# A change to a kernel

A Trainium2 kernel in Tile. Each change is traced through the code before it is run; then its result is given, and at the end why.

## The inputs

From the reference program:

~~~python
D_MODEL = 1024
BATCH = 1
SEQ = 1024
DEPTH = 2
N_MIXERS = 2
CONV_EXPAND = 2
CONV_WIDTH = D_MODEL * CONV_EXPAND
CONV_K = 3
HEAD_DIM = 64
HEADS_PER_GROUP = D_MODEL // HEAD_DIM
DILATED_GROUPS = ((128, 1), (512, 4), (2048, 16))
N_GROUPS = len(DILATED_GROUPS)
ATTN_WIDTH = HEADS_PER_GROUP * HEAD_DIM
QKV_COLS = N_GROUPS * 3 * ATTN_WIDTH
BLOCK = 128
N_BUCKETS = 32
MAX_DISTANCE = 2048
EPS = 1e-6
N_CONV_LAYERS = (DEPTH + 1) // 2
N_ATTN_LAYERS = DEPTH // 2
kernel_name = "hybrid_shortconv_dilated_attn_trunk"
_drawn_inputs = setup_inputs
def setup_inputs(seed: int = 0) -> dict:
    key = jax.random.key(seed)
    ks = jax.random.split(key, 12)
    f32 = jnp.float32
    nc, na = N_CONV_LAYERS, N_ATTN_LAYERS
    x = jax.random.normal(ks[0], (BATCH, SEQ, D_MODEL), f32)
    conv_norm = 1.0 + 0.1 * jax.random.normal(ks[1], (nc, D_MODEL), f32)
    conv_w_in = jax.random.normal(ks[2], (nc, D_MODEL, 4 * CONV_WIDTH), f32) * D_MODEL ** -0.5
    conv_w = jax.random.normal(ks[3], (nc, CONV_K, CONV_WIDTH), f32) * CONV_K ** -0.5
    conv_w_out = jax.random.normal(ks[4], (nc, CONV_WIDTH, D_MODEL), f32) * CONV_WIDTH ** -0.5
    attn_norm = 1.0 + 0.1 * jax.random.normal(ks[5], (na, D_MODEL), f32)
    attn_w_in = jax.random.normal(ks[6], (na, D_MODEL, QKV_COLS + ATTN_WIDTH), f32) * D_MODEL ** -0.5
    attn_q_gain = 1.0 + 0.1 * jax.random.normal(ks[7], (na, N_GROUPS, HEAD_DIM), f32)
    attn_k_gain = 1.0 + 0.1 * jax.random.normal(ks[8], (na, N_GROUPS, HEAD_DIM), f32)
    attn_w_out = jax.random.normal(ks[9], (na, ATTN_WIDTH, D_MODEL), f32) * ATTN_WIDTH ** -0.5
    rel_bias = 0.5 * jax.random.normal(ks[10], (N_BUCKETS, N_GROUPS * HEADS_PER_GROUP), f32)
    return {"x": x, "conv_norm": conv_norm, "conv_w_in": conv_w_in, "conv_w": conv_w,
            "conv_w_out": conv_w_out, "attn_norm": attn_norm, "attn_w_in": attn_w_in,
            "attn_q_gain": attn_q_gain, "attn_k_gain": attn_k_gain, "attn_w_out": attn_w_out,
            "rel_bias": rel_bias}
def setup_inputs(seed=0):
    import zlib
    import numpy as np
    out = dict(_drawn_inputs(seed))
    spreads = {}
    factors = {'attn_norm': 4.017, 'attn_q_gain': 8.0, 'attn_k_gain': 8.0}
    for name, (base, spread) in spreads.items():
        noise = np.random.default_rng([zlib.crc32(name.encode()), seed]).standard_normal(out[name].shape)
        drawn = base * np.exp(spread * noise) if base else spread * noise
        out[name] = __import__('jax').numpy.asarray(drawn.astype(out[name].dtype))
    for name, factor in factors.items():
        out[name] = (out[name] * factor).astype(out[name].dtype)
    return out
~~~

## The kernel

This version passes the check below. Parts that the changes do not touch are left out, as marked.

~~~python
import math
from contextlib import ExitStack
import numpy as np
import concourse.bass as bass
import concourse.tile as tile
from concourse import mybir
from concourse._compat import with_exitstack
F32 = mybir.dt.float32
F32R = mybir.dt.float32r
I32 = mybir.dt.int32
AF = mybir.ActivationFunctionType
OP = mybir.AluOpType
AX = mybir.AxisListType
PSUM = bass.MemoryType.PSUM
DRAM = bass.MemoryType.DRAM
P = 128
D = 1024
S = 1024
KT = D // P
HALF = 512
E = 2048
NE = E // P
H = 16
HP = H // 2
G = 3
EPS = 1e-6
NEG = -1.0e30
@with_exitstack
def trunk(ctx: ExitStack, tc: tile.TileContext, a, out):
    nc = tc.nc
    consts = ctx.enter_context(tc.tile_pool(name="consts", bufs=1))
    dram = ctx.enter_context(tc.tile_pool(name="dram", bufs=1, space=DRAM))
    bigp = ctx.enter_context(tc.tile_pool(name="bigp", bufs=1))
    wp = ctx.enter_context(tc.tile_pool(name="wp", bufs=4))
    def const(name, shape):
        t = consts.tile(shape, F32, name=name)
        nc.gpsimd.dma_start(t, a[name])
        return t
    def load_w(src, n=1024):
        lo = wp.tile([P, 1024], F32R, name="wlo", tag="wlo", bufs=3)[:, :n]
        hi = wp.tile([P, 1024], F32R, name="whi", tag="whi", bufs=3)[:, :n]
        raw = wp.tile([P, 1024], F32, name="wraw", tag="wraw", bufs=2)[:, :n]
        nc.sync.dma_start(raw, src)
        nc.scalar.activation(hi, raw, AF.Copy)
        nc.vector.tensor_tensor(lo, raw, hi.bitcast(F32), op=OP.subtract)
        return hi, lo
    def rsqrt(pool, src, n, name, y=None):
        if y is None:
            y = pool.tile([P, n], F32, name=name, tag=name)
        t = pool.tile([P, n], F32, name=name + "t", tag=name + "t")
        nc.vector.tensor_scalar(y.bitcast(I32), src.bitcast(I32), -0.5, 1597463007.0, op0=OP.mult, op1=OP.add)
        for _ in range(3):
            nc.vector.tensor_tensor(t, y, y, op=OP.mult)
            nc.vector.scalar_tensor_tensor(t, t, -0.5, src, op0=OP.mult, op1=OP.mult)
            nc.vector.scalar_tensor_tensor(y, t, 1.5, y, op0=OP.add, op1=OP.mult)
        return y
    g1 = const("conv_norm", [P, KT])
    ident = const("ident", [P, P])
    ones = consts.tile([P, 1], F32, name="ones")
    nc.gpsimd.memset(ones, 1.0)
    ms2 = consts.tile([P, 24], F32, name="ms2")
    sqacc = consts.tile([P, S], F32, name="sqacc")
    def mean_square(pool, acc, ps, n, view):
        for j in range(n):
            nc.tensor.matmul(ps[:, j:j + 1], view(acc, j), ones, start=True, stop=True)
    bigs = ExitStack()
    big = bigs.enter_context(tc.tile_pool(name="big", bufs=1))
    h = big.tile([P, KT, 2, S], F32R, name="h", tag="big")
    y32 = bigp.tile([P, NE, S], F32, name="y32", tag="big")
    x1d = dram.tile([KT, P, S], F32, name="x1d")
    vecd = dram.tile([G, H, 512], F32, name="vecd")
    sk0 = dram.tile([H, P * 385], F32, name="sk0")
    sk1 = dram.tile([H, P * 385], F32, name="sk1")
    sk2 = dram.tile([H, P * 257], F32, name="sk2")
    szd = dram.tile([HP, P, S], F32, name="szd")
    yd = dram.tile([HP, P, S], F32, name="yd")
    od = dram.tile([HP, S, 2, 132], F32, name="od")
    with tc.tile_pool(name="rp", bufs=1) as rp, tc.tile_pool(name="cps", bufs=7, space=PSUM) as cps, \
            tc.tile_pool(name="cst", bufs=1, space=PSUM) as cst:
        R = rp.tile([P, S], F32, name="R")
        R2 = rp.tile([P, S], F32, name="R2")
        with tc.tile_pool(name="xp", bufs=8) as xp:
            for hf in range(2):
                cs = slice(hf * HALF, hf * HALF + HALF)
                for kt in range(KT):
                    xt = xp.tile([P, HALF], F32, name="xt", tag="xt")
                    (nc.sync if kt % 2 else nc.scalar).dma_start(xt, a["x"][hf, kt])
                    hi, lo = h[:, kt, 0, cs], h[:, kt, 1, cs]
                    nc.scalar.activation(hi, xt, AF.Copy, scale=g1[:, kt:kt + 1])
                    nc.vector.scalar_tensor_tensor(lo, xt, g1[:, kt:kt + 1], hi.bitcast(F32), op0=OP.mult,
                                                   op1=OP.subtract)
                    if kt == 0:
                        nc.scalar.activation(sqacc[:, cs], xt, AF.Square)
                    else:
                        sq = xp.tile([P, HALF], F32, name="sq", tag="sq", bufs=2)
                        nc.scalar.activation(sq, xt, AF.Square)
                        nc.gpsimd.tensor_tensor(sqacc[:, cs], sqacc[:, cs], sq, op=OP.add)
                ps = cst.tile([P, HALF], F32, name="st", tag="st")
                mean_square(xp, sqacc, ps, 4, lambda t, j: t[:, hf * HALF + j * P:hf * HALF + (j + 1) * P])
                ms = xp.tile([P, 4], F32, name="ms", tag="ms")
                nc.vector.tensor_scalar(ms, ps[:, :4], 1.0 / D, EPS, op0=OP.mult, op1=OP.add)
                rt = rsqrt(xp, ms, 4, "rt")
                pb = cst.tile([P, HALF], F32, name="st", tag="st")
                for j in range(4):
                    nc.tensor.transpose(pb[:, j * P:(j + 1) * P], rt[:, j:j + 1].to_broadcast([P, P]), ident)
                nc.scalar.activation(R[:, cs], pb, AF.Copy)
                nc.scalar.activation(R2[:, cs], R[:, cs], AF.Square)
        cw = const("conv_w", [P, NE, 3])
        g2 = const("attn_norm", [P, KT])
        def tables(vp, v):
            if v == 0:
                nc.gpsimd.dma_start(rel[:32], a["rel_bias"])
                nc.gpsimd.memset(rel[32:33], NEG)
            oh = vp.tile([33, 512], F32, name="oh", tag="oh", bufs=1)
            nc.gpsimd.dma_start(oh, a["onehot"][v])
            pv = cst.tile([P, HALF], F32, name="st", tag="st")
            nc.tensor.matmul(pv[:H], rel[:, v * H:(v + 1) * H], oh, start=True, stop=True)
            vs = vp.tile([H, 512], F32, name="vs", tag="vs", bufs=1)
            nc.scalar.activation(vs, pv[:H], AF.Copy)
            nc.gpsimd.dma_start(vecd[v], vs)
        def skew(v, h0):
            sk, w = ((sk0, 384), (sk1, 384), (sk2, 256))[v]
            nc.gpsimd.dma_start(sk[h0:h0 + 4].rearrange("h (i m) -> i h m", m=w + 1)[:, :, :w],
                                vecd[v, h0:h0 + 4][None, :, :w].to_broadcast([P, 4, w]))
        with tc.tile_pool(name="cp", bufs=2) as cp:
            rel = cp.tile([33, G * H], F32, name="rel", tag="rel", bufs=1)
            for e in range(NE):
                if e == 1:
                    for v in range(G):
                        tables(cp, v)
                elif 2 <= e < 14:
                    skew((e - 2) // 4, 4 * ((e - 2) % 4))
                vb = cp.tile([P, 2 + S], F32, name="vb", tag="vb")
                nc.gpsimd.memset(vb[:, 0:2], 0.0)
                us, sz, pB = {}, {}, {}
                W = {}
                def unit(k, hf):
                    cs = slice(hf * HALF, hf * HALF + HALF)
                    if k not in W:
                        W[k] = load_w(a["conv_w_in"][e, k])
                    whi, wlo = W[k]
                    ps = cps.tile([P, HALF], F32, name="pp", tag="pp")
                    for kt in range(KT):
                        ws = slice(kt * P, kt * P + P)
                        nc.tensor.matmul(ps, whi[:, ws], h[:, kt, 0, cs], start=(kt == 0), stop=False)
                        nc.tensor.matmul(ps, whi[:, ws], h[:, kt, 1, cs], start=False, stop=False)
                        nc.tensor.matmul(ps, wlo[:, ws], h[:, kt, 0, cs], start=False, stop=(kt == KT - 1))
                    if k == 0:
                        us[hf] = cp.tile([P, HALF], F32, name="us", tag="us")
                        nc.vector.tensor_tensor(us[hf], ps, R2[:, cs], op=OP.mult)
                    elif k == 1:
                        nc.vector.tensor_tensor(vb[:, 2 + hf * HALF:2 + hf * HALF + HALF], ps, us[hf], op=OP.mult)
                    elif k == 2:
                        zs = cp.tile([P, HALF], F32, name="zs", tag="zs")
                        nc.vector.tensor_tensor(zs, ps, R[:, cs], op=OP.mult)
                        sz[hf] = cp.tile([P, HALF], F32, name="sz", tag="sz")
                        nc.scalar.activation(sz[hf], zs, AF.Silu)
                        nc.gpsimd.tensor_tensor(sz[hf], sz[hf], R[:, cs], op=OP.mult)
                    else:
                        t = cp.tile([P, HALF], F32, name="t", tag="t")
                        o = hf * HALF
                        nc.scalar.activation(t, vb[:, o:o + HALF], AF.Copy, scale=cw[:, e, 0:1])
                        nc.vector.scalar_tensor_tensor(t, vb[:, o + 1:o + 1 + HALF], cw[:, e, 1:2], t, op0=OP.mult,
                                                       op1=OP.add)
                        nc.vector.scalar_tensor_tensor(t, vb[:, o + 2:o + 2 + HALF], cw[:, e, 2:3], t, op0=OP.mult,
                                                       op1=OP.add)
                        nc.vector.tensor_tensor(t, ps, t, op=OP.mult)
                        nc.gpsimd.tensor_tensor(y32[:, e, cs], t, sz[hf], op=OP.mult)
                if e == 0:
                    order = [(k, hf) for ks in ((0, 1), (2, 3)) for hf in range(2) for k in ks]
                else:
                    order = [(k, hf) for k in range(4) for hf in range(2)]
                for k, hf in order:
                    unit(k, hf)
    yhl = big.tile([P, NE, 2, HALF], F32R, name="yhl", tag="big")
    with tc.tile_pool(name="ops", bufs=7, space=PSUM) as ops, tc.tile_pool(name="op", bufs=3) as op, \
            tc.tile_pool(name="x1p", bufs=10) as x1p:
        x1t = {}
        h1 = None
        def split(hf):
            cs = slice(hf * HALF, hf * HALF + HALF)
            for kt in range(NE):
                hi, lo = yhl[:, kt, 0], yhl[:, kt, 1]
                nc.scalar.activation(hi, y32[:, kt, cs], AF.Copy)
                nc.vector.tensor_tensor(lo, y32[:, kt, cs], hi.bitcast(F32), op=OP.subtract)
        def make_h1(hf, dt):
            cs = slice(hf * HALF, hf * HALF + HALF)
            hi, lo = h1[:, dt, 0, cs], h1[:, dt, 1, cs]
            nc.scalar.activation(hi, x1t[hf, dt], AF.Copy, scale=g2[:, dt:dt + 1])
            nc.vector.scalar_tensor_tensor(lo, x1t[hf, dt], g2[:, dt:dt + 1], hi.bitcast(F32), op0=OP.mult,
                                           op1=OP.subtract)
        for hf in range(2):
            cs = slice(hf * HALF, hf * HALF + HALF)
            split(hf)
            if hf == 1:
                h1 = bigp.tile([P, KT, 2, S], F32R, name="h1", tag="big")
                for dt in range(KT):
                    make_h1(0, dt)
            for dt in range(KT):
                xt = op.tile([P, HALF], F32, name="xr", tag="xr")
                nc.gpsimd.dma_start(xt, a["x"][hf, dt])
                ps = ops.tile([P, HALF], F32, name="pp", tag="pp")
# ... lines 203 to 210 left out
                x1 = x1p.tile([P, HALF], F32, name="x1", tag="x1")
# ... lines 212 to 216 left out
                else:
                    sq = op.tile([P, HALF], F32, name="sq", tag="sq", bufs=2)
# ... lines 219 to 224 left out
    gain = const("gain", [P, G, 2])
    nc.vector.tensor_scalar(gain[:, :, 0:1], gain[:, :, 0:1], 0.125, None, op0=OP.mult)
    rtok = consts.tile([P, 24], F32, name="rtok")
    er2 = consts.tile([P, 32], F32, name="er2")
    with tc.tile_pool(name="pp", bufs=3, space=PSUM) as pp, tc.tile_pool(name="sp", bufs=2, space=PSUM) as sp, \
            tc.tile_pool(name="ptp", bufs=1, space=PSUM) as ptp, tc.tile_pool(name="opp", bufs=2, space=PSUM) as opp, \
            tc.tile_pool(name="ap", bufs=2) as ap, tc.tile_pool(name="sm", bufs=2) as sm, \
            tc.manual_schedule(engines={mybir.EngineType.PE}):
        def temp(shape):
            t = ap.tile(shape, F32, name="tmp", tag="tmp", bufs=4)
            return t
        def raw_tile():
            t = ap.tile([P, HALF], F32, name="raw", tag="raw", bufs=4)
            return t
        def qk_tile(dt):
            t = ap.tile([P, S], dt, name="qk", tag="qk", bufs=10)
            return t
        R1 = sqacc
        def stats():
            ps = pp.tile([P, HALF], F32, name="pp", tag="pp")
            for g in range(G):
                mean_square(sm, sqacc, ps[:, 8 * g:], 8, lambda t, j: blk(t, g, j))
            nc.vector.tensor_scalar(ms2, ps[:, :24], 1.0 / D, EPS, op0=OP.mult, op1=OP.add)
            rsqrt(sm, ms2, 24, "rt", rtok)
            for hf in range(2):
                pb = pp.tile([P, HALF], F32, name="pp", tag="pp")
                for j in range(4):
                    b = hf * 4 + j
                    nc.tensor.transpose(pb[:, j * P:(j + 1) * P], rtok[:, b:b + 1].to_broadcast([P, P]), ident)
                nc.scalar.activation(R1[:, hf * HALF:(hf + 1) * HALF], pb, AF.Copy)
                pb2 = pp.tile([P, HALF], F32, name="pp", tag="pp")
                for j in range(4):
                    b = hf * 4 + j
                    nc.tensor.transpose(pb2[:, j * P:(j + 1) * P], ms2[:, b:b + 1].to_broadcast([P, P]), ident)
                mt = temp([P, HALF])
                nc.vector.transpose(mt.rearrange("p (c q) -> p c q", q=32), pb2.rearrange("p (c q) -> p c q", q=32))
                nc.vector.tensor_scalar(er2[:, hf * 16:(hf + 1) * 16],
                                        mt.rearrange("p (c q) -> p c q", q=32)[:, :, 0], EPS, None, op0=OP.mult)
        def blk(t, g, b):
            if g == 0:
                return t[:, b * P:(b + 1) * P]
            if g == 1:
                return t.rearrange("p (n s c) -> p c n s", n=2, c=4)[:, b // 2, b % 2]
            return t.rearrange("p (i r) -> p r i", r=8)[:, b]
        items = []
        marks = {}
        def item(load=None):
            it = {"load": load, "thunks": [], "w": None}
            items.append(it)
            return it
        def project(it, load, hfs, done):
            it = item(load) if it is None else it
            def kt_step(hf, kt):
                cs = slice(hf * HALF, hf * HALF + HALF)
                whi, wlo = it["w"]
                if kt == 0:
                    it["ps"] = pp.tile([P, HALF], F32, name="pp", tag="pp")
                ps = it["ps"]
                ws = slice(kt * P, kt * P + P)
                nc.tensor.matmul(ps, whi[:, ws], h1[:, kt, 0, cs], start=(kt == 0), stop=False)
                nc.tensor.matmul(ps, whi[:, ws], h1[:, kt, 1, cs], start=False, stop=False)
                nc.tensor.matmul(ps, wlo[:, ws], h1[:, kt, 0, cs], start=False, stop=(kt == KT - 1))
                if kt == KT - 1:
                    done(hf, ps)
            for hf in hfs:
                for kt in range(KT):
                    it["thunks"].append((0.645, lambda hf=hf, kt=kt: kt_step(hf, kt)))
        def proj_z(hp):
            def done(hf, ps):
                cs = slice(hf * HALF, hf * HALF + HALF)
                zs = temp([P, HALF])
                nc.vector.tensor_tensor(zs, ps, R1[:, cs], op=OP.mult)
                nc.scalar.activation(zs, zs, AF.Silu)
                nc.gpsimd.dma_start(szd[hp, :, cs], zs)
            project(None, lambda: load_w(a["wz"][hp]), (0, 1), done)
        QK = {}
        def proj_qk(hp, g):
            u = {}
            def done(which):
                def f(hf, ps):
                    if "st" not in u:
                        u["st"] = sm.tile([P, 2, 32], F32, name="st", tag="st")
                    raw = raw_tile()
                    u[which, hf] = raw
                    nc.scalar.activation(raw, ps, AF.Copy, scale=gain[:, g, which:which + 1])
                    sq = temp([P, HALF])
                    nc.scalar.activation(sq, ps, AF.Square)
                    nc.vector.tensor_reduce(out=u["st"][:, which, hf * 16:(hf + 1) * 16],
                                            in_=sq.rearrange("p (c q) -> p c q", q=32), op=OP.add, axis=AX.X,
                                            apply_transpose=True)
                return f
            for which in range(2):
                project(None, lambda which=which: load_w(a["wqk"][hp, g, which]), (0, 1), done(which))
            def norm():
                pst = pp.tile([P, HALF], F32, name="pp", tag="pp")
                nc.tensor.matmul(pst[:, :64], swap, u["st"].rearrange("p w c -> p (w c)"), start=True, stop=True)
                ag = sm.tile([P, 2, 32], F32, name="ag", tag="ag")
                nc.vector.scalar_tensor_tensor(ag, pst[:, :64].rearrange("p (w c) -> p w c", w=2), 1.0 / 64,
                                               er2[:, None, :].to_broadcast([P, 2, 32]), op0=OP.mult, op1=OP.add)
                ri = rsqrt(sm, ag.rearrange("p w c -> p (w c)"), 64, "ri")
                if g == 2:
                    t = [qk_tile(F32), qk_tile(F32)]
                else:
                    t = [qk_tile(F32R) for _ in range(5)]
                    q0, q1, ql, k0, k1 = t
                    q0f, q1f, k0f, k1f = (x.bitcast(F32) for x in (q0, q1, k0, k1))
                QK[hp, g] = t
                lo, up = slice(0, 64), slice(64, 128)
                for which in range(2):
                    for hf in range(2):
                        cs = slice(hf * HALF, hf * HALF + HALF)
                        raw = u[which, hf]
                        rb = temp([P, HALF])
                        nc.vector.transpose(rb.rearrange("p (c q) -> p c q", q=32),
                                            ri[:, which * 32 + hf * 16:which * 32 + (hf + 1) * 16, None]
                                            .to_broadcast([P, 16, 32]))
                        if g == 2:
                            nc.gpsimd.tensor_tensor(t[which][:, cs], raw, rb, op=OP.mult)
                            continue
                        nc.gpsimd.tensor_tensor(raw, raw, rb, op=OP.mult)
                        if which == 0:
                            nc.scalar.activation(q0[lo, cs], raw[lo], AF.Copy)
                            nc.scalar.activation(q0[up, cs], raw[lo], AF.Copy)
                            nc.scalar.activation(q1[lo, cs], raw[up], AF.Copy)
                            nc.scalar.activation(q1[up, cs], raw[up], AF.Copy)
                            nc.vector.tensor_tensor(ql[lo, cs], raw[lo], q0f[lo, cs], op=OP.subtract)
                            nc.vector.tensor_tensor(ql[up, cs], raw[up], q1f[up, cs], op=OP.subtract)
                        else:
                            nc.scalar.activation(k0[lo, cs], raw[lo], AF.Copy)
                            nc.scalar.activation(k1[up, cs], raw[up], AF.Copy)
                            nc.vector.tensor_tensor(k0[up, cs], raw[lo], k0f[lo, cs], op=OP.subtract)
                            nc.vector.tensor_tensor(k1[lo, cs], raw[up], k1f[up, cs], op=OP.subtract)
            return norm
        VS = {}
        def proj_v(quad, g):
            it = item(lambda: (load_w(a["wv"][quad, g, 0]), load_w(a["wv"][quad, g, 1])))
            wide = {}
            def step(b, kt):
                if (quad, g) not in VS:
                    VS[quad, g] = ap.tile([P, 8, 256], F32, name="V", tag="V")
                V = VS[quad, g]
                if b % 2 == 0 and kt == 0:
                    wide["ps"] = pp.tile([P, 2, 256], F32, name="pp", tag="pp")
                ps = wide["ps"][:, b % 2]
                whi, wlo = it["w"][kt // 4]
                ws = slice((kt % 4) * 256, (kt % 4) * 256 + 256)
                hs, hl = blk(h1[:, kt, 0], g, b), blk(h1[:, kt, 1], g, b)
                nc.tensor.matmul(ps, hs, whi[:, ws], start=(kt == 0), stop=False)
                nc.tensor.matmul(ps, hs, wlo[:, ws], start=False, stop=False)
                nc.tensor.matmul(ps, hl, whi[:, ws], start=False, stop=(kt == KT - 1))
                if kt == KT - 1 and b % 2:
                    for j in (b - 1, b):
                        nc.scalar.activation(V[:, j], wide["ps"][:, j % 2], AF.Copy,
                                             scale=rtok[:, 8 * g + j:8 * g + j + 1])
            for b in range(8):
                for kt in range(KT):
                    it["thunks"].append((0.325, lambda b=b, kt=kt: step(b, kt)))
        flip = [0]
        def copy(dst, src):
            flip[0] += 1
            if flip[0] % 2:
                nc.vector.tensor_copy(dst, src)
            else:
                nc.scalar.activation(dst, src, AF.Copy)
        def attention(hp, g):
# ... lines 390 to 392 left out
            def begin():
# ... lines 394 to 396 left out
                for s in range(2):
                    b0 = ap.tile([P, 256], F32, name="bt", tag="bt", bufs=4)
# ... lines 399 to 402 left out
                if g == 2:
                    u["or"] = ap.tile([P, 8, 2, 132], F32, name="or", tag="or", bufs=1)
                    nc.gpsimd.dma_start(u["or"], od[hp].rearrange("(i r) g e -> i r g e", r=8))
                    u["sz"] = ap.tile([P, S], F32, name="sz", tag="sz")
                    nc.gpsimd.dma_start(u["sz"], szd[hp])
                u["nl"] = sm.tile([P, 8, 4], F32, name="nl", tag="nl", bufs=3)
            def nml(j, s):
                return u["nl"][:, j, s:s + 1], u["nl"][:, j, 2 + s:3 + s]
            def make(s, js, po_new, po_last, first):
                st = {}
                hs = lo if s == 0 else up
                def A():
# ... lines 415 to 417 left out
                    ps = sp.tile([P, 4, P], F32, name="ps", tag="ps")
                    xs = ap.tile([P, 4, P], F32, name="xs", tag="xs")
# ... lines 420 to 449 left out
                def B():
                    pt = ptp.tile([P, 4, P], F32, name="pt", tag="pt")
                    n = len(st["c"])
                    for i, c in enumerate(st["c"]):
                        nc.tensor.transpose(pt[:, i], st["xs"][:, c[0]], ident)
                    pts = ap.tile([P, 4, P], F32, name="pts", tag="pts")
                    copy(pts[:, :n], pt[:, :n])
                    st["pts"] = pts
                def C():
                    if po_new:
                        u["po"] = opp.tile([P, 4, P], F32, name="po", tag="po")
                    po = u["po"]
                    V = VS[quad, g]
                    c0 = (hp % 2) * 128 + 64 * s
                    for i, (x, j, vb, f, l) in enumerate(st["c"]):
                        nc.tensor.matmul(po[:, j % 4, 64 * s:64 * s + 64], st["pts"][:, i], V[:, vb, c0:c0 + 64],
                                         start=f, stop=l)
                    if po_last:
                        finish(js[-1] // 4)
                return [A, B, C]
            def finish(q):
                if g < 2:
                    ow = ap.tile([P, 4, 132], F32, name="ow", tag="ow", bufs=1)
# ... lines 473 to 483 left out
                f = sm.tile([P, 4, 3, 2], F32, name="f", tag="f")
                den = sm.tile([P, 4, 3, 2], F32, name="den", tag="den")
                mx = sm.tile([P, 4, 1, 2], F32, name="mx", tag="mx")
# ... lines 487 to 499 left out
                def weigh(eng, o, i, w):
                    eng.tensor_tensor(o, i, f[:, :, w, :, None].to_broadcast([P, 4, 2, 64]), op=OP.mult)
# ... lines 502 to 507 left out
            def D(q):
                pt = ptp.tile([P, 4, P], F32, name="pt", tag="pt")
                for rr in range(4):
                    nc.tensor.transpose(pt[:, rr], u["oa", q][:, rr].rearrange("p s e -> p (s e)"), ident)
                yv = u["sz"].rearrange("p (i r) -> p r i", r=8)[:, 4 * q:4 * q + 4]
                nc.vector.tensor_tensor(yv, pt, yv, op=OP.mult)
                if q == 1:
                    nc.gpsimd.dma_start(yd[hp], u["sz"])
            steps = []
            for q in range(2):
                for s in range(2):
                    for js in ([[4 * q, 4 * q + 1, 4 * q + 2, 4 * q + 3]] if g == 2 else
                               [[4 * q, 4 * q + 1], [4 * q + 2, 4 * q + 3]]):
                        first = not steps
                        po_new = s == 0 and js[0] == 4 * q
                        po_last = s == 1 and js[-1] == 4 * q + 3
                        steps.append(make(s, js, po_new, po_last, first))
                        if g == 2 and po_last:
                            steps[-1] += [lambda: None, lambda q=q: D(q)]
            return steps
        units = []
        for quad in range(4):
            for g in range(G):
                for hp in (2 * quad, 2 * quad + 1):
                    units.append((hp, g))
        pending = None
        for n, (hp, g) in enumerate(units):
            norm = proj_qk(hp, g)
            if pending is not None:
                items[pending[0]]["thunks"].insert(4 if pending[2] else 8, (0.15, pending[1]))
            pending = (len(items), norm, hp % 2 == 1)
            if hp % 2 == 0:
                proj_v(hp // 2, g)
            if n == 0:
                items[1]["thunks"].append((1.0, stats))
                for i in range(HP):
                    proj_z(i)
            marks[hp, g] = len(items)
        items.append({"load": None, "thunks": [(0.15, pending[1])], "w": None})
        y2 = {}
        def split_y(kt):
            if not y2:
                y2[-1] = bigp.tile([P, KT, 2, S], F32R, name="y2", tag="big")
            hl = y2[-1][:, kt]
            for hf in range(2):
                cs = slice(hf * HALF, hf * HALF + HALF)
                yt = raw_tile()
                nc.sync.dma_start(yt, yd[kt, :, cs])
                nc.scalar.activation(hl[:, 0, cs], yt, AF.Copy)
                nc.vector.tensor_tensor(hl[:, 1, cs], yt, hl[:, 0, cs].bitcast(F32), op=OP.subtract)
        part = {}
        def out1(dt):
            it = item(lambda: load_w(a["wo1"][dt], 768))
            def step(hf, kt):
                cs = slice(hf * HALF, hf * HALF + HALF)
                if dt == 0 and hf == 0 and kt == 0:
                    for i in range(6):
                        split_y(i)
                if hf == 0 and kt == 0:
                    part[dt] = qk_tile(F32)
                    nc.gpsimd.dma_start(part[dt], x1d[dt])
                whi, wlo = it["w"]
                if kt == 0:
                    it["ps"] = pp.tile([P, HALF], F32, name="pp", tag="pp")
                ps = it["ps"]
                ws = slice(kt * P, kt * P + P)
                hl = y2[-1][:, kt]
                nc.tensor.matmul(ps, whi[:, ws], hl[:, 0, cs], start=(kt == 0), stop=False)
                nc.tensor.matmul(ps, whi[:, ws], hl[:, 1, cs], start=False, stop=False)
                nc.tensor.matmul(ps, wlo[:, ws], hl[:, 0, cs], start=False, stop=(kt == 5))
                if kt == 5:
                    nc.vector.tensor_tensor(part[dt][:, cs], ps, part[dt][:, cs], op=OP.add)
            for hf in range(2):
                for kt in range(6):
                    it["thunks"].append((0.645, lambda hf=hf, kt=kt: step(hf, kt)))
        for dt in range(KT):
            out1(dt)
        flat = []
        ends = {}
        for n, it in enumerate(items):
            if n == 0:
                flat.append((0, lambda it=it: it.update(w=it["load"]())))
            if n + 1 < len(items) and items[n + 1]["load"]:
                flat.append((0, lambda nx=items[n + 1]: nx.update(w=nx["load"]())))
            flat += it["thunks"]
            for k, v in marks.items():
                if v == n:
                    ends[k] = sum(c for c, _ in flat)
        pos = [0, 0.0]
        def fill(to):
            while pos[0] < len(flat) and pos[1] < to:
                c, f = flat[pos[0]]
                f()
                pos[0] += 1
                pos[1] += c
        LEAD = 8.0
        steps = []
        total = sum(c for c, _ in flat)
        for n, un in enumerate(units):
            st = attention(*un)
            t0 = ends[un] + LEAD
            t1 = ends[units[n + 1]] + LEAD if n + 1 < len(units) else t0 + 24.0
            for i, x in enumerate(st):
                steps.append((t0 + (t1 - t0) * i / len(st), (t1 - t0) / len(st), x))
        for k in range(len(steps) + 4):
            for lag in range(5):
                if 0 <= k - lag < len(steps) and lag < len(steps[k - lag][2]):
                    if k < len(steps):
                        fill(steps[k][0] + steps[k][1] * lag / 3)
                    steps[k - lag][2][lag]()
        fill(1e9)
        split_y(6)
        split_y(7)
        w2 = [load_w(a["wo2"][i]) for i in range(2)]
        for dt in range(KT):
            ws = slice(dt * P, dt * P + P)
            for hf in range(2):
                cs = slice(hf * HALF, hf * HALF + HALF)
                ps = pp.tile([P, HALF], F32, name="pp", tag="pp")
                for i in range(2):
                    hl = y2[-1][:, 6 + i]
                    nc.tensor.matmul(ps, w2[i][0][:, ws], hl[:, 0, cs], start=(i == 0), stop=False)
                    nc.tensor.matmul(ps, w2[i][0][:, ws], hl[:, 1, cs], start=False, stop=False)
                    nc.tensor.matmul(ps, w2[i][1][:, ws], hl[:, 0, cs], start=False, stop=(i == 1))
                nc.vector.tensor_tensor(part[dt][:, cs], ps, part[dt][:, cs], op=OP.add)
                nc.sync.dma_start(out[dt, :, cs], part[dt][:, cs])
def t5_bucket(dist):
    d = np.maximum(dist, 1).astype(np.float32)
    large = 16 + (np.log(d / np.float32(16)) / np.float32(math.log(2048 / 16)) * np.float32(16)).astype(np.int32)
    return np.where(dist < 16, dist, np.minimum(large, 31))
def onehots():
    oh = np.zeros((G, 33, 512), np.float32)
    m = np.arange(512)
    n = 127 - m
    for v, (step, dil, ok) in enumerate([
            (255 - m, 1, m < 383),
            (255 - m, 4, m < 383),
            (n // 2, 16, (m < 255) & (n % 2 == 0))]):
        ok = ok & (step >= 0) & (step <= 128)
        row = np.where(ok, t5_bucket(np.clip(step, 0, 128) * dil), 32)
        oh[v, row, m] = 1.0
    return oh
def blocks(w, kt, n):
    k, c = w.shape
    return np.ascontiguousarray(w.reshape(k // (kt * P), kt, P, c // n, n).transpose(3, 0, 2, 1, 4)
                                .reshape(c // n, k // (kt * P), P, kt * n))
def kernel(x, conv_norm, conv_w_in, conv_w, conv_w_out, attn_norm, attn_w_in, attn_q_gain, attn_k_gain, attn_w_out,
# ... lines 655 to 666 left out
    arrays = {
# ... lines 668 to 678 left out
        "gain": f(np.tile(np.stack([np.asarray(attn_q_gain)[0], np.asarray(attn_k_gain)[0]], 1), (1, 1, 2))
# ... lines 680 to 686 left out
    args = {n: nc.dram_tensor(f"in_{n}", v.shape, mybir.dt.from_np(v.dtype), kind="ExternalInput").ap()
            for n, v in arrays.items()}
    o = nc.dram_tensor("out_x", (KT, P, S), F32, kind="ExternalOutput").ap()
# ... lines 690 to 694 left out
~~~

## The check

Each version is built for the chip and then run in the instruction-level simulator with its race detector on. The run must end, and the outputs must be finite and agree with the reference within bounds. A version can fail by a data race, a semaphore race, a deadlock, NaN or inf, wrong values, a read of memory that it has not written, or a refusal by the build. The simulator fills memory that was never written with NaN and refuses most reads of bytes that still belong to an earlier tile. Tile gives a tile its slot at its first write; tiles of one tag take their slots in the order in which the code first writes them, while other ready work may be reordered; a deadlock over slots is found when the kernel is built. The race detector takes semaphore waits and drains, with what follows from them, as order. Queue order serves between TensorE's matmuls and transposes, except in the row-tile case below; on another engine it does not order a compute instruction's write after an earlier compute instruction's read, whatever the distance. It also counts as data races, when nothing orders them, two engines on one PSUM bank and 32-partition quadrant, reads included; two matmuls from different row tiles of one tiling mode into one bank and quadrant; and two Pool instructions in which different Q7 cores both read or both write the same 16 partitions, the cores being counted from each operand's start partition. A wait on an engine's compute instruction covers its earlier compute instructions. Most reads of SBUF or PSUM bytes last written under another tensor's name are refused, padding included.

## Change 1, to the kernel above

~~~diff
--- before.py
+++ after.py
@@ -79,32 +79,33 @@
             tc.tile_pool(name="cst", bufs=1, space=PSUM) as cst:
         R = rp.tile([P, S], F32, name="R")
         R2 = rp.tile([P, S], F32, name="R2")
-        with tc.tile_pool(name="xp", bufs=8) as xp:
-            for hf in range(2):
-                cs = slice(hf * HALF, hf * HALF + HALF)
-                for kt in range(KT):
-                    xt = xp.tile([P, HALF], F32, name="xt", tag="xt")
-                    (nc.sync if kt % 2 else nc.scalar).dma_start(xt, a["x"][hf, kt])
-                    hi, lo = h[:, kt, 0, cs], h[:, kt, 1, cs]
-                    nc.scalar.activation(hi, xt, AF.Copy, scale=g1[:, kt:kt + 1])
-                    nc.vector.scalar_tensor_tensor(lo, xt, g1[:, kt:kt + 1], hi.bitcast(F32), op0=OP.mult,
-                                                   op1=OP.subtract)
-                    if kt == 0:
-                        nc.scalar.activation(sqacc[:, cs], xt, AF.Square)
-                    else:
-                        sq = xp.tile([P, HALF], F32, name="sq", tag="sq", bufs=2)
-                        nc.scalar.activation(sq, xt, AF.Square)
-                        nc.gpsimd.tensor_tensor(sqacc[:, cs], sqacc[:, cs], sq, op=OP.add)
-                ps = cst.tile([P, HALF], F32, name="st", tag="st")
-                mean_square(xp, sqacc, ps, 4, lambda t, j: t[:, hf * HALF + j * P:hf * HALF + (j + 1) * P])
-                ms = xp.tile([P, 4], F32, name="ms", tag="ms")
-                nc.vector.tensor_scalar(ms, ps[:, :4], 1.0 / D, EPS, op0=OP.mult, op1=OP.add)
-                rt = rsqrt(xp, ms, 4, "rt")
-                pb = cst.tile([P, HALF], F32, name="st", tag="st")
-                for j in range(4):
-                    nc.tensor.transpose(pb[:, j * P:(j + 1) * P], rt[:, j:j + 1].to_broadcast([P, P]), ident)
-                nc.scalar.activation(R[:, cs], pb, AF.Copy)
-                nc.scalar.activation(R2[:, cs], R[:, cs], AF.Square)
+        def load_x(hf):
+            cs = slice(hf * HALF, hf * HALF + HALF)
+            for kt in range(KT):
+                xt = y32[:, 8 + kt, cs]
+                nc.sync.dma_start(xt, a["x"][hf, kt])
+                hi, lo = h[:, kt, 0, cs], h[:, kt, 1, cs]
+                nc.scalar.activation(hi, xt, AF.Copy, scale=g1[:, kt:kt + 1])
+                nc.vector.scalar_tensor_tensor(lo, xt, g1[:, kt:kt + 1], hi.bitcast(F32), op0=OP.mult,
+                                               op1=OP.subtract)
+                if kt == 0:
+                    nc.scalar.activation(sqacc[:, cs], xt, AF.Square)
+                else:
+                    sq = cp.tile([P, HALF], F32, name="sq", tag="us")
+                    nc.scalar.activation(sq, xt, AF.Square)
+                    nc.gpsimd.tensor_tensor(sqacc[:, cs], sqacc[:, cs], sq, op=OP.add)
+        def row_stats(hf):
+            cs = slice(hf * HALF, hf * HALF + HALF)
+            ps = cst.tile([P, HALF], F32, name="st", tag="st")
+            mean_square(cp, sqacc, ps, 4, lambda t, j: t[:, hf * HALF + j * P:hf * HALF + (j + 1) * P])
+            ms = cp.tile([P, 4], F32, name="ms", tag="ms")
+            nc.vector.tensor_scalar(ms, ps[:, :4], 1.0 / D, EPS, op0=OP.mult, op1=OP.add)
+            rt = rsqrt(cp, ms, 4, "rt")
+            pb = cst.tile([P, HALF], F32, name="st", tag="st")
+            for j in range(4):
+                nc.tensor.transpose(pb[:, j * P:(j + 1) * P], rt[:, j:j + 1].to_broadcast([P, P]), ident)
+            nc.scalar.activation(R[:, cs], pb, AF.Copy)
+            nc.scalar.activation(R2[:, cs], R[:, cs], AF.Square)
         cw = const("conv_w", [P, NE, 3])
         g2 = const("attn_norm", [P, KT])
         def tables(vp, v):
@@ -135,6 +136,8 @@
                 us, sz, pB = {}, {}, {}
                 W = {}
                 def unit(k, hf):
+                    evac(k, hf, products(k, hf))
+                def products(k, hf):
                     cs = slice(hf * HALF, hf * HALF + HALF)
                     if k not in W:
                         W[k] = load_w(a["conv_w_in"][e, k])
@@ -145,6 +148,9 @@
                         nc.tensor.matmul(ps, whi[:, ws], h[:, kt, 0, cs], start=(kt == 0), stop=False)
                         nc.tensor.matmul(ps, whi[:, ws], h[:, kt, 1, cs], start=False, stop=False)
                         nc.tensor.matmul(ps, wlo[:, ws], h[:, kt, 0, cs], start=False, stop=(kt == KT - 1))
+                    return ps
+                def evac(k, hf, ps):
+                    cs = slice(hf * HALF, hf * HALF + HALF)
                     if k == 0:
                         us[hf] = cp.tile([P, HALF], F32, name="us", tag="us")
                         nc.vector.tensor_tensor(us[hf], ps, R2[:, cs], op=OP.mult)
@@ -167,11 +173,18 @@
                         nc.vector.tensor_tensor(t, ps, t, op=OP.mult)
                         nc.gpsimd.tensor_tensor(y32[:, e, cs], t, sz[hf], op=OP.mult)
                 if e == 0:
-                    order = [(k, hf) for ks in ((0, 1), (2, 3)) for hf in range(2) for k in ks]
+                    for hf in range(2):
+                        load_x(hf)
+                        ps = {k: products(k, hf) for k in range(3)}
+                        row_stats(hf)
+                        for k in range(3):
+                            evac(k, hf, ps[k])
+                    unit(3, 0)
+                    unit(3, 1)
                 else:
-                    order = [(k, hf) for k in range(4) for hf in range(2)]
-                for k, hf in order:
-                    unit(k, hf)
+                    for k in range(4):
+                        for hf in range(2):
+                            unit(k, hf)
     yhl = big.tile([P, NE, 2, HALF], F32R, name="yhl", tag="big")
     with tc.tile_pool(name="ops", bufs=7, space=PSUM) as ops, tc.tile_pool(name="op", bufs=3) as op, \
             tc.tile_pool(name="x1p", bufs=10) as x1p:
@@ -246,6 +259,7 @@
                 mean_square(sm, sqacc, ps[:, 8 * g:], 8, lambda t, j: blk(t, g, j))
             nc.vector.tensor_scalar(ms2, ps[:, :24], 1.0 / D, EPS, op0=OP.mult, op1=OP.add)
             rsqrt(sm, ms2, 24, "rt", rtok)
+        def spread():
             for hf in range(2):
                 pb = pp.tile([P, HALF], F32, name="pp", tag="pp")
                 for j in range(4):
@@ -321,40 +335,36 @@
                 ag = sm.tile([P, 2, 32], F32, name="ag", tag="ag")
                 nc.vector.scalar_tensor_tensor(ag, pst[:, :64].rearrange("p (w c) -> p w c", w=2), 1.0 / 64,
                                                er2[:, None, :].to_broadcast([P, 2, 32]), op0=OP.mult, op1=OP.add)
-                ri = rsqrt(sm, ag.rearrange("p w c -> p (w c)"), 64, "ri")
+                u["ri"] = rsqrt(sm, ag.rearrange("p w c -> p (w c)"), 64, "ri")
+                QK[hp, g] = [qk_tile(F32) for _ in range(2)] if g == 2 else [qk_tile(F32R) for _ in range(5)]
+            def scale(which, hf):
+                lo, up = slice(0, 64), slice(64, 128)
+                t = QK[hp, g]
+                cs = slice(hf * HALF, hf * HALF + HALF)
+                raw = u[which, hf]
+                rb = temp([P, HALF])
+                nc.vector.transpose(rb.rearrange("p (c q) -> p c q", q=32),
+                                    u["ri"][:, which * 32 + hf * 16:which * 32 + (hf + 1) * 16, None]
+                                    .to_broadcast([P, 16, 32]))
                 if g == 2:
-                    t = [qk_tile(F32), qk_tile(F32)]
+                    nc.gpsimd.tensor_tensor(t[which][:, cs], raw, rb, op=OP.mult)
+                    return
+                q0, q1, ql, k0, k1 = t
+                q0f, q1f, k0f, k1f = (x.bitcast(F32) for x in (q0, q1, k0, k1))
+                nc.gpsimd.tensor_tensor(raw, raw, rb, op=OP.mult)
+                if which == 0:
+                    nc.scalar.activation(q0[lo, cs], raw[lo], AF.Copy)
+                    nc.scalar.activation(q0[up, cs], raw[lo], AF.Copy)
+                    nc.scalar.activation(q1[lo, cs], raw[up], AF.Copy)
+                    nc.scalar.activation(q1[up, cs], raw[up], AF.Copy)
+                    nc.vector.tensor_tensor(ql[lo, cs], raw[lo], q0f[lo, cs], op=OP.subtract)
+                    nc.vector.tensor_tensor(ql[up, cs], raw[up], q1f[up, cs], op=OP.subtract)
                 else:
-                    t = [qk_tile(F32R) for _ in range(5)]
-                    q0, q1, ql, k0, k1 = t
-                    q0f, q1f, k0f, k1f = (x.bitcast(F32) for x in (q0, q1, k0, k1))
-                QK[hp, g] = t
-                lo, up = slice(0, 64), slice(64, 128)
-                for which in range(2):
-                    for hf in range(2):
-                        cs = slice(hf * HALF, hf * HALF + HALF)
-                        raw = u[which, hf]
-                        rb = temp([P, HALF])
-                        nc.vector.transpose(rb.rearrange("p (c q) -> p c q", q=32),
-                                            ri[:, which * 32 + hf * 16:which * 32 + (hf + 1) * 16, None]
-                                            .to_broadcast([P, 16, 32]))
-                        if g == 2:
-                            nc.gpsimd.tensor_tensor(t[which][:, cs], raw, rb, op=OP.mult)
-                            continue
-                        nc.gpsimd.tensor_tensor(raw, raw, rb, op=OP.mult)
-                        if which == 0:
-                            nc.scalar.activation(q0[lo, cs], raw[lo], AF.Copy)
-                            nc.scalar.activation(q0[up, cs], raw[lo], AF.Copy)
-                            nc.scalar.activation(q1[lo, cs], raw[up], AF.Copy)
-                            nc.scalar.activation(q1[up, cs], raw[up], AF.Copy)
-                            nc.vector.tensor_tensor(ql[lo, cs], raw[lo], q0f[lo, cs], op=OP.subtract)
-                            nc.vector.tensor_tensor(ql[up, cs], raw[up], q1f[up, cs], op=OP.subtract)
-                        else:
-                            nc.scalar.activation(k0[lo, cs], raw[lo], AF.Copy)
-                            nc.scalar.activation(k1[up, cs], raw[up], AF.Copy)
-                            nc.vector.tensor_tensor(k0[up, cs], raw[lo], k0f[lo, cs], op=OP.subtract)
-                            nc.vector.tensor_tensor(k1[lo, cs], raw[up], k1f[up, cs], op=OP.subtract)
-            return norm
+                    nc.scalar.activation(k0[lo, cs], raw[lo], AF.Copy)
+                    nc.scalar.activation(k1[up, cs], raw[up], AF.Copy)
+                    nc.vector.tensor_tensor(k0[up, cs], raw[lo], k0f[lo, cs], op=OP.subtract)
+                    nc.vector.tensor_tensor(k1[lo, cs], raw[up], k1f[up, cs], op=OP.subtract)
+            return [norm] + [lambda w=w, hf=hf: scale(w, hf) for hf in range(2) for w in range(2)]
         VS = {}
         def proj_v(quad, g):
             it = item(lambda: (load_w(a["wv"][quad, g, 0]), load_w(a["wv"][quad, g, 1])))
@@ -530,20 +540,23 @@
             for g in range(G):
                 for hp in (2 * quad, 2 * quad + 1):
                     units.append((hp, g))
+        def place(th, fs, gap):
+            for i, f in enumerate(fs):
+                th.insert((i + 1) * (gap - 1) + i, (0.15 if i == 0 else 0.0, f))
         pending = None
         for n, (hp, g) in enumerate(units):
             norm = proj_qk(hp, g)
             if pending is not None:
-                items[pending[0]]["thunks"].insert(4 if pending[2] else 8, (0.15, pending[1]))
+                place(items[pending[0]]["thunks"], pending[1], 4 if pending[2] else 8)
             pending = (len(items), norm, hp % 2 == 1)
             if hp % 2 == 0:
                 proj_v(hp // 2, g)
             if n == 0:
-                items[1]["thunks"].append((1.0, stats))
+                items[1]["thunks"].insert(4, (5.0, stats))
+                items[1]["thunks"].append((2.0, spread))
                 for i in range(HP):
                     proj_z(i)
             marks[hp, g] = len(items)
-        items.append({"load": None, "thunks": [(0.15, pending[1])], "w": None})
         y2 = {}
         def split_y(kt):
             if not y2:
@@ -580,8 +593,10 @@
             for hf in range(2):
                 for kt in range(6):
                     it["thunks"].append((0.645, lambda hf=hf, kt=kt: step(hf, kt)))
+        tail = len(items)
         for dt in range(KT):
             out1(dt)
+        items[tail]["thunks"][:0] = [x for fn in pending[1] for x in ((1.5, lambda: None), (0.0, fn))]
         flat = []
         ends = {}
         for n, it in enumerate(items):
@@ -600,7 +615,7 @@
                 f()
                 pos[0] += 1
                 pos[1] += c
-        LEAD = 8.0
+        LEAD = 14.0
         steps = []
         total = sum(c for c, _ in flat)
         for n, un in enumerate(units):
@@ -614,7 +629,8 @@
                 if 0 <= k - lag < len(steps) and lag < len(steps[k - lag][2]):
                     if k < len(steps):
                         fill(steps[k][0] + steps[k][1] * lag / 3)
-                    steps[k - lag][2][lag]()
+                    with tc.high_priority(offset=400):
+                        steps[k - lag][2][lag]()
         fill(1e9)
         split_y(6)
         split_y(7)
~~~

### Trace

1. The hunks in order.
 - Input stage: pool `xp` goes. `load_x(hf)` DMAs x into `y32[:, 8 + kt, cs]`, and `sq` takes tag `us` of `cp` (2 slots). `row_stats(hf)` takes `ms`, `rt`, `rtt` from `cp` and `st` from `cst`.
 - `unit` splits into `products` (PSUM `pp`, 7 banks) and `evac`.
 - e = 0 runs load, products k = 0..2, stats and evac per half, then `unit(3, 0)` and `unit(3, 1)`.
 - `stats` splits into `stats` and `spread`.
 - `norm` splits into `norm` and four `scale` calls (tags `raw`, `tmp`, `qk`, `ri`).
 - `place` spreads these five. `stats` goes to index 4 of item 1 and `spread` to its end. The closing norm item goes, and its calls lead the first `out1` item.
 - `LEAD` becomes 14, and attention steps run under `tc.high_priority(offset=400)`.

2. Names in the input stage. `load_x` and `row_stats` use `cp`, which is bound later by `with tc.tile_pool(name="cp", bufs=2) as cp`. The calls sit inside that block, so the closure finds it. `evac` and `products` are defined before any call, and each sets its own `cs`. `attention` uses `lo` and `up`. The old `up` was local to `norm`, so attention has its own definition in the left-out lines 390 to 392.

3. Does x in `y32` rows 8..15 spoil the conv result? The DMA writes these rows. ACT and DVE read them in `load_x`. The next writer is `nc.gpsimd.tensor_tensor(y32[:, e, cs], t, sz[hf], op=OP.mult)` at e = 8..15. It is the same tile under the same name, so Tile sees the write-after-read and places the wait. `split` reads row kt only after every e has replaced its row in both halves, so no x remains.

4. Tag `us` at e = 0: seven `sq`, then `us[0]`, seven more `sq`, then `us[1]`, over two slots. Could `us[0]` block the second load for ever? `us[0]` needs `R2` of half 0 and the k = 0 product, both from half 0. `evac(1, 0)` is its last reader and comes before `load_x(1)`. Half 1 may be delayed, but no cycle forms.

5. Weights at e = 0: W[0], W[1], W[2] stay live over both halves and fill the three `whi` and `wlo` slots. W[3] comes with `unit(3, 0)`, after `products(0, 1)` has read W[0] for the last time. That release depends on nothing of W[3]. Three `pp` banks are open per half against seven. The `st` bank passes from `ps` to `pb` once `ms` is read.

6. First reads at e = 0: `unit(3, 0)` reads `vb` columns 0..513; the memset wrote 0..1 and `evac(1, 0)` wrote 2..513. `unit(3, 1)` reads 512..1025, which `evac(1, 1)` completed. `sz[0]` and `sz[1]` hold the two slots until then. `R` and `R2` of each half are written before its evacuation.

7. Space: `cp` gains three tiny tags with two slots each, about 192 bytes at 32-byte padding. Formed in bytes: `big` and `bigp` 131072, `wp` 32768, `rp` 8192, `cp` about 29120, printed constants under 6000. That is near 207000 against about 212992, the usable figure the Trainium skill gives (SBUF). The attention pools gain no tag.

8. Stats: items 0 and 1 are the first unit's q and k projections. `stats` runs after kt = 0..3 of item 1 while that bank accumulates. It takes its own `pp` tile; of the three slots, the needed one held item 0's first half, already copied to `raw`. Bits are cleared per bank and quadrant (PSUM page of the Trainium skill), so the starts in the stats bank do not touch the open group. `spread` then overwrites `sqacc` through `R1`, after all 24 stats matmuls have read it. Item 2 is the V item: it needs `rtok`, and its norm needs `er2`; both precede it. `proj_z` follows `spread`.

9. Tag `raw` has four slots, all held by one unit. For an odd hp, gap 4 gives insert positions 3, 7, 11, 15, 19: norm after kt thunk 2, then scales (0,0), (1,0), (0,1), (1,1) after thunks 5, 8, 11, 14. The next unit's first `raw` is written at thunk 7, after scale (0,0) frees a slot; its second at thunk 15, after all four. For an even hp, positions 7, 15, 23, 31, 39 lie in the 64-thunk V item, which writes no `raw`. Both closed.

10. Tag `qk`, ten slots: does the larger LEAD hold tiles past their successors on the fixed PE order? Count from an even unit's start T in a steady group. Projection items cost 10.32 (10.47 with a norm), V 20.95, the period 62.38. The even unit's end is T + 52.06, so its attention starts at T + 66.06. The odd one starts at T + 86.85, and the next even at T + 128.44.
 - Last A of the even unit with eight steps: T + 84.25. The next even unit's first scale: T + 62.38 + 20.79 + 4.70 = T + 87.87. The margin is 3.6.
 - Last A of the odd unit: T + 123.24. The next odd unit's first scale: about T + 128.8.
 The third group's two tiles per unit only loosen this. The body of A is partly left out; as the lag-0 score step it should be the q and k reader, since B and C as printed read `xs`, `pts` and V.

11. Is Q or K complete when A runs? The odd unit's last scale comes near T + 72.2, before T + 86.85. The even unit's scales end inside the V item, before T + 41.8, and its A starts at T + 66.06.

12. V has two slots. Group 0's odd C calls end a few units past T + 128.4. Group 2's first V write comes after T + 124.8 + 20.8 = T + 145.6. It closes with room.

13. Tail: in the last group the tail item starts at T + 62.38. Five no-ops at 1.5 put `out1(0)` near T + 69.9. `split_y(0..5)` reads `yd` of hp up to 5, which D wrote more than a group earlier. `y2` takes the `big` slot after the last read of `h1`. `part[0]` at T + 69.9 needs slots of the g = 1 units, whose last A is near T + 60.9. `part[6]` and `part[7]` come after T + 116 and reuse hp 6's g = 2 tiles, last read by A near T + 85. Eight parts and the last unit's two tiles make exactly ten. `split_y(6)` and `split_y(7)` stay after `fill(1e9)` and all steps.

14. `ri` lives through four scales, with two slots. The next unit's norm takes the other slot, and the one after that follows all earlier scales. `rb` is written and consumed inside one `scale`.

15. `high_priority` moves ready work on engines other than PE. Slots of a tag still follow code order, and Tile's dependencies still bind. The Trainium skill does not say anything about this call; what remains is whether the builder takes it with `offset`.

16. Weighing: no fault was met. The riskiest new access is the delayed read of `qk` tiles under LEAD 14. It closes with 3.6 units to spare, as `fill(steps[k][0] + steps[k][1] * lag / 3)` ahead of the last A stops before the successor's first `scale`. The reuse of `y32` for x closes by the whole-row overwrite at e = 8..15. The forecast is a pass, with the left-out lines of A and the priority call as the remaining doubt.

Verdict before the run: it passes the check (chance of passing: 86 in 100).

### Result

The version passed the check.

## Why change 1 passed

A near version deadlocked:

~~~text
DeadlockException: Deadlock detected!
Tile raw_16839 (needed by I-16840, InstDMACopy from kernel.py::568) is waiting for a slot of tag 'raw' (without tag= or offset=, a tile's tag is its name) of pool 'ap' (bufs=4); all of that tag's slots are held by raw_16630, raw_16679, raw_16739, raw_16789.
Tile whi_17066 (needed by I-17069, InstActivation from kernel.py::44) is waiting for a slot of tag 'whi' (without tag= or offset=, a tile's tag is its name) of pool 'wp' (bufs=3); all of that tag's slots are held by whi_16685, whi_16795, whi_16992.
[cut]
~~~

From that version to this one:

~~~diff
--- before.py
+++ after.py
@@ -597,6 +597,5 @@
         for dt in range(KT):
             out1(dt)
-        place(items[tail]["thunks"], pending[1], 2)
-        items[tail]["thunks"].insert(0, (6.0, lambda: None))
+        items[tail]["thunks"][:0] = [x for fn in pending[1] for x in ((1.5, lambda: None), (0.0, fn))]
         flat = []
         ends = {}
~~~

The most fragile place is the tail, where the last unit's norm and scales meet the first `out1` item over tag `raw` (`bufs=4`). `proj_qk`'s `done` leaves that unit's four `raw` tiles live until `scale` reads them, and `scale` needs `norm`'s `swap` matmul. The first `out1` thunk calls `split_y(0)` to `split_y(5)`, which writes twelve more `raw` tiles, two per call.

Here `items[tail]["thunks"][:0] = [...]` puts `norm` and all four `scale` calls before that thunk, so all four slots have their last readers ahead of the first `split_y` write.

The near version's `place(..., 2)` inserted at 1, 3, 5, 7, 9, behind thunk 0; the 6.0 no-op went in front. `split_y` then waited for a `raw` slot held by four tiles; in code order the last four written before `split_y` are the last unit's. Their scales waited for the `swap` matmul, which stood on PE, under `tc.manual_schedule`, behind `out1` matmuls waiting for `split_y`. The message names the tile waited for (`raw_16839`, needed by an `InstDMACopy`; in the printed code only `yt` is a `raw` tile written by DMA) and its holders. The `whi_17066` wait is likely a consequence.

The deciding rule comes from the code and the stated check: tiles of one tag are first written in code order, and PE order is fixed. The near version yielded no program.

The trace in hindsight. The recounted positions 3, 7, 11, 15, 19 and 7 to 39, the margin of 3.6, T + 69.9 and the ten `qk` slots all agree with the code.

The deciding place was passed by: step 9 closes `raw` for odd and even units inside the loop, and step 13 handles the tail through `yd`, `y2` and `part` without counting the `raw` tiles that `split_y` takes. Step 16 names `qk` as the riskiest access, whereas the near version broke on `raw`.

Steps 2 and 10 rested on left-out lines of `attention` and `make`. The result settles the doubts about `high_priority` with `offset` and the left-out definition of `up` for the build and simulator. On a chip: not run.

To carry over. When deferred work is moved into a later item under a fixed PE order, list every tile tag that the item's first thunk writes, and check that the deferred readers of the held slots come before that thunk.
